# A change to a kernel

A Trainium2 kernel in raw Bass. Each change is traced through the code before it is run; then its result is given, and at the end why.

## The inputs

From the reference program:

~~~python
D_MODEL = 1024
BATCH = 1
SEQ = 256
DEPTH = 2
CHUNK = 64
RMS_EPS = 1e-6
CONV_WIDTH = D_MODEL // 2
SHORT_CONV_K = 3
SB_HEADS = 8
SB_HEAD_DIM = 64
SB_WIDTH = SB_HEADS * SB_HEAD_DIM
Q_BLOCK = 128
EVEN_PROJ = 3 * CONV_WIDTH + 3 * SB_WIDTH
EVEN_MIX = CONV_WIDTH + SB_WIDTH
D_INNER = 2 * D_MODEL
SSM_HEAD_DIM = 64
SSM_HEADS = D_INNER // SSM_HEAD_DIM
SSM_GROUPS = 8
SSM_HPG = SSM_HEADS // SSM_GROUPS
SSM_STATE = 128
SSM_CONV_K = 4
SSM_CONV_DIM = D_INNER + 2 * SSM_GROUPS * SSM_STATE
ODD_PROJ = D_INNER + SSM_CONV_DIM + SSM_HEADS
N_EXPERT_GROUPS = 4
EXPERTS_PER_GROUP = 8
N_EXPERTS = N_EXPERT_GROUPS * EXPERTS_PER_GROUP
TOP_K_EXPERT = 2
EXPERT_FF = 512
MOE_BLOCK = 256
kernel_name = 'hybrid_conv_stickbreak_ssd_hmoe'
~~~

The reference program's inputs, by name, type and shape:

~~~text
x: float32 [1, 256, 1024]
even_w_in: float32 [1, 1024, 3072]
even_conv_w: float32 [1, 3, 512]
even_w_out: float32 [1, 1024, 1024]
odd_in_proj: float32 [1, 1024, 6176]
odd_conv_w: float32 [1, 4, 4096]
odd_conv_b: float32 [1, 4096]
odd_dt_bias: float32 [1, 32]
odd_a_log: float32 [1, 32]
odd_d_skip: float32 [1, 32]
odd_norm_w: float32 [1, 2048]
odd_out_proj: float32 [1, 2048, 1024]
norm_mix: float32 [2, 1024]
norm_ffn: float32 [2, 1024]
router_g_w: float32 [2, 1024, 4]
router_g_b: float32 [2, 4]
router_e_w: float32 [2, 4, 1024, 8]
router_e_b: float32 [2, 4, 8]
expert_w_gate: float32 [2, 32, 1024, 512]
expert_w_up: float32 [2, 32, 1024, 512]
expert_w_down: float32 [2, 32, 512, 1024]
final_norm: float32 [1024]
~~~

## The kernel

This version passes the check below. Parts that the changes do not touch are left out, as marked.

~~~python
from contextlib import ExitStack
import concourse.bass as bass
from concourse import mybir
F32 = mybir.dt.float32
BF16 = mybir.dt.bfloat16
I32 = mybir.dt.int32
ALU = mybir.AluOpType
ACT = mybir.ActivationFunctionType
AX = mybir.AxisListType.X
P = 128
D = 1024
KC = D // P
TT = 2
SEQ = TT * P
EVEN_UNITS = 4
ODD_UNITS = 8
HPG = 4
HD = 64
# ... lines 19 to 24 left out
FF = 512
# ... lines 26 to 31 left out
NORMS = 5
MAXB = SEQ // CAP
EPS = 1e-6
# ... lines 35 to 43 left out
    def link(self, ins):
        ins.then_inc(self.sem, 1)
        self.n += 1
        self.eng.wait_ge(self.sem, self.base + self.n)
SEMS = """
x_in0 x_in1 par_vec par_conv par_head par_row par_wr fnorm_in out_stored
consts_pool
c0_in c1_in c2_in wo_in
# ... lines 52 to 59 stand in the diff
cs_copied cs_out csr_in seg_done decay_done cb_done xst_done xdt_done y_done yz_done yss_done yms_done yguess mix1_done
logits route_d route_e mask_done ranks table_done pos_t pg_done
# ... lines 62 to 64 left out
def trunk_program(nc, x, even_w_in, even_conv_w, even_w_out, odd_in_proj, odd_conv_w, odd_conv_b,
# ... lines 66 to 68 left out
    with ExitStack() as ctx:
# ... lines 70 to 73 left out
        S = {n: ctx.enter_context(nc.semaphore(n)) for n in SEMS}
        h = sb("h", [P, TT, D])
        hs = sb("hs", [P, TT, KC, P])
        hnT = sb("hnT", [P, KC, SEQ])
        w_gu = [sb(f"w_gu{s}", [P, 2, KC, FF]) for s in range(2)]
        w_dn = [sb(f"w_dn{s}", [P, FF // P, D]) for s in range(2)]
# ... lines 80 to 85 stand in the diff
        lower = sb("lower", [P, P])
        strict = sb("strict", [P, P])
        ones = sb("ones", [P, P])
# ... lines 89 to 93 left out
        minus_half = sb("minus_half", [P, TT])
        turned = sb("turned", [NE, NE // QUAD, 2 * QUAD - 1])
        nmix = sb("nmix", [P, 2, KC])
        nffn = sb("nffn", [P, 2, KC])
        conv_raw = sb("conv_raw", [P, P])
        vec_raw = sb("vec_raw", [60, P])
        conv_cols = sb("conv_cols_sb", [P, P])
        vec_cols = sb("vec_cols", [P, 60])
# ... lines 102 to 108 left out
        st = sb("st", [P, 6, TT])
# ... lines 110 to 112 left out
        arena = sb("arena", [P, ARENA])
# ... lines 114 to 117 left out
            def take(*shape, rows=P):
                n = 1
                for k in shape:
                    n *= k
                v = arena[0:rows, at[0]:at[0] + n]
                at[0] += n
                assert at[0] <= limit, at[0]
                if len(shape) == 2:
                    v = v.rearrange("p (a b) -> p a b", a=shape[0])
                if len(shape) == 3:
                    v = v.rearrange("p (a b c) -> p a b c", a=shape[0], b=shape[1])
                return v
            return take
# ... lines 131 to 141 stand in the diff
        sz = [take(2, SEQ) for _ in range(2)]
        xT = [take(2, SEQ) for _ in range(2)]
        bcT = [take(2, SEQ) for _ in range(2)]
# ... lines 145 to 154 left out
        take = carve(XDN)
# ... lines 156 to 174 left out
        ov_first = take(OV_LIST)
        ov_cum, ov_ids, ov_base = take(NE), take(OV_LIST), take(OV_LIST)
# ... lines 177 to 184 stand in the diff
        sums = st[:, 0:4, :].rearrange("p a t -> p (a t)").rearrange("p (t a) -> p t a", t=TT)
        fnorm = hnT[:, 0:4, :].rearrange("p a b -> p (a b)")
        y_out = w_c[0][:, :, :, :].rearrange("p k a b -> p (k a b)").rearrange("p (t d) -> p t d", t=TT)
        acc = ps("acc", [P, 4, 512])
        pa, pb, wa, wb = (ps(n, [P, 512]) for n in ("pa", "pb", "wa", "wb"))
        BANKS = [pa, pb, wa, wb]
        pa2, pb2 = (b[:, :].rearrange("p (a b) -> p a b", a=2) for b in (pa, pb))
        B_ps = pb
        o_B = pa
        XG = pb[:, :].rearrange("p (k s) -> p k s", k=KC // 2)
        o_XG = pb[:, 0:256].rearrange("p (k s) -> p k s", k=KC)
        Y_ps = wb[:, 256:512]
        GU = [b[:, 0:256].rearrange("p (g n) -> p g n", g=2) for b in (wa, pa)]
# ... lines 198 to 204 stand in the diff
        cs_d = nc.dram_tensor("cs_rows", (HEADS, SEQ), F32, kind="Internal").ap()
# ... lines 206 to 222 stand in the diff
                if c < 2:
                    first = u * 256 + (0, XB0)[c]
                    sp_.dma_start(w_c[c][:, :, :, :].rearrange("p k a b -> p k (a b)"),
                                  w_in_o[:, :, first:first + 256]).then_inc((S["c0_in"], S["c1_in"])[c], 16)
                else:
# ... lines 228 to 234 stand in the diff
                    sp_.wait_ge(S["decay_done"], g)
                sp_.dma_start(csr, cs_d[HPG * g:HPG * g + HPG, :].partition_broadcast(P)).then_inc(S["csr_in"], 16)
            def expert_part(l, e, part, after=None):
                s = SLOT[e]
                if after is not None:
                    sp_.wait_ge(S["dn_done" if part == 2 else "gu_done"], after + 1)
                w = (expert_w_gate, expert_w_up, expert_w_down)[part][l, ds(e, 1), :, :]
                if part < 2:
                    sp_.dma_start(w_gu[s][:, part], w.rearrange("a (p k) f -> p (a k) f", k=KC)
                                  ).then_inc((S["gu_in0"], S["gu_in1"], S["gu_in2"])[s], 16)
                else:
                    sp_.dma_start(w_dn[s][:, :, :], w.rearrange("a (j p) n -> p (a j) n", p=P)
                                  ).then_inc((S["dn_in0"], S["dn_in1"], S["dn_in2"])[s], 16)
# ... lines 248 to 264 left out
            def expert_stream(l):
                for e in range(3, NE):
# ... lines 267 to 271 left out
                    for part in range(3):
# ... lines 273 to 295 stand in the diff
            for c in (2, 1, 0):
# ... lines 297 to 303 left out
            for g in range(ODD_UNITS - 1):
# ... lines 305 to 310 left out
                if g + 2 < ODD_UNITS:
                    expert_part(1, (1, 1, 1, 0, 0, 0)[g], g % 3, (NE - 2, NE - 2, NE - 2, NE - 1, NE - 1, NE - 1)[g])
            rows_odd(ODD_UNITS - 1)
            sp_.wait_ge(S["z1_done"], ODD_UNITS)
# ... lines 315 to 321 stand in the diff
            for t in range(TT):
# ... lines 323 to 326 left out
        def _(pool):
            chain = Chain(pool, S["pool_chain"])
# ... lines 329 to 342 left out
            nc.gpsimd.affine_select(out=upper[:, :], in_=ones[:, :], compare_op=ALU.is_ge, fill=0.0,
                                    base=0, pattern=[[1, P]], channel_multiplier=-1)
            nc.gpsimd.affine_select(out=lower[:, :], in_=ones[:, :], compare_op=ALU.is_ge, fill=0.0,
# ... lines 346 to 353 stand in the diff
            chain = Chain(act, S["act_chain"])
            def af(*a, **k):
                return nc.scalar.activation(*a, **k)
            act.preload_act_table_set("natural_log_exp_and_others")
            act.dma_start(nmix[:, :, :], norm_mix.rearrange("l (p k) -> p l k", k=KC)).then_inc(S["par_vec"], 16)
            act.dma_start(conv_raw[:, :], odd_conv_w[0].rearrange("k (t c) -> (k t) c", c=P)).then_inc(S["par_conv"], 16)
            act.dma_start(vec_raw[0:32, :], odd_conv_b[0].rearrange("(t c) -> t c", c=P)).then_inc(S["par_conv"], 16)
            act.dma_start(vec_raw[32:48, :], odd_norm_w[0].rearrange("(t c) -> t c", c=P)).then_inc(S["par_conv"], 16)
            act.dma_start(vec_raw[48:60, :], even_conv_w[0].rearrange("k (t c) -> (k t) c", c=P)).then_inc(S["par_conv"], 16)
            def late_params():
                act.dma_start(nffn[:, :, :], norm_ffn.rearrange("l (p k) -> p l k", k=KC)).then_inc(S["par_wr"], 16)
                for l in range(2):
                    act.dma_start(wr[:, l, :, 0:NG],
                                  router_g_w[l].rearrange("(p k) g -> p k g", k=KC)).then_inc(S["par_wr"], 16)
                    for g in range(NG):
                        act.dma_start(wr[:, l, :, NG + EPG * g:NG + EPG * g + EPG],
                                      router_e_w[l, g].rearrange("(p k) e -> p k e", k=KC)).then_inc(S["par_wr"], 16)
# ... lines 371 to 375 left out
                act.dma_start(wdt[:, :, :], w_in_o[:, :, DT0:DT0 + HEADS]).then_inc(S["par_head"], 16)
# ... lines 377 to 422 stand in the diff
                act.wait_ge(S["att_in"], u + 1)
# ... lines 424 to 447 stand in the diff
                if j == 0:
# ... lines 449 to 453 left out
            def overflow(k):
                act.wait_ge(S["ov_gu"], k + 1)
                af(o_eg, GU[0][:, 0, :], ACT.Exp, scale=-1.0).then_inc(S["ov_exp"], 1)
                act.wait_ge(S["ov_ht"], k + 1)
                af(o_hT, HT_ps, ACT.Copy).then_inc(S["ov_htc"], 1)
                act.wait_ge(S["ov_dn"], k + 1)
                af(o_y, Y_ps, ACT.Copy).then_inc(S["ov_yc"], 1)
            def moe(l):
# ... lines 462 to 467 left out
                af(ee[:, :, 0:5], dd[:, :, 0:5], ACT.Exp).then_inc(S["route_e"], 1)
                act.wait_ge(S["pos_t"], l + 1)
                af(PG, wa[0:NE, :], ACT.Copy).then_inc(S["pg_done"], 1)
                for e in range(NE):
                    E = NE * l + e
                    act.wait_ge(S["gu_done"], E + 1)
                    af(eg, GU[e % 2][:, 0, :], ACT.Exp, scale=-1.0).then_inc(S["gexp"], 1)
# ... lines 475 to 477 left out
                    af(hT, HT_ps, ACT.Copy).then_inc(S["ht_copied"], 1)
# ... lines 479 to 500 left out
            def odd_x(g):
# ... lines 502 to 505 left out
                first_tap(pb2, [g * 2, g * 2 + 1]).then_inc(S["x1_tap"], 1)
# ... lines 507 to 509 left out
            def odd_bc_tap(g):
# ... lines 511 to 513 left out
                first_tap(pa2, [g + 16, g + 24]).then_inc(S["bc_tap"], 1)
# ... lines 515 to 518 left out
            def odd_decay(g):
                act.wait_ge(S["seg_done"], g + 1)
                af(decay[:, 0:2, :, :], decay[:, 0:2, :, :], ACT.Exp)
                af(decay[:, 2, :, :], csr[:, :, P:], ACT.Exp).then_inc(S["decay_done"], 1)
            def odd_rstd(g):
                act.wait_ge(S["yms_done"], g + 1)
                chain.link(af(rg, ms, ACT.Ln))
                af(rg, rg, ACT.Exp, scale=-0.5).then_inc(S["yguess"], 1)
# ... lines 527 to 531 left out
            af(dta, dta, ACT.Ln, bias=one_c[:, :]).then_inc(S["dt_ln"], 1)
            af(w0, alog[:, :], ACT.Exp).then_inc(S["alog_exp"], 1)
            act.wait_ge(S["cum_done"], 1)
            af(csT[:, :], wa[0:HEADS, 0:SEQ], ACT.Copy).then_inc(S["cs_copied"], 1)
# ... lines 536 to 538 left out
            af(w0, dtw, ACT.Exp).then_inc(S["alog_exp"], 1)
# ... lines 540 to 543 left out
            for g in range(ODD_UNITS):
                more = g + 1 < ODD_UNITS
# ... lines 546 to 556 left out
        def _(dve):
            chain = Chain(dve, S["dve_chain"])
            v = nc.vector
            link = chain.link
            def newton(r, x, tmp):
                link(v.tensor_tensor(tmp, r, r, ALU.mult))
# ... lines 563 to 586 stand in the diff
            for m in range(2 * QUAD - 1):
                v.tensor_copy(turned[:, :, m:m + 1], ident[0:NE, (QUAD - 1 - m) % QUAD:NE:QUAD].unsqueeze(2))
            v.memset(ch[:, 0:2], 0.0)
# ... lines 590 to 649 stand in the diff
                    return a.unsqueeze(2).to_broadcast([P, TT, n])
# ... lines 651 to 657 left out
            def route(l):
# ... lines 659 to 673 left out
                v.tensor_tensor(dd[:, :, 4:5], m2.unsqueeze(2), m1.unsqueeze(2), ALU.subtract).then_inc(S["route_d"], 1)
                v.tensor_tensor(mask, oh1, oh2, ALU.add).then_inc(S["mask_done"], 1)
# ... lines 676 to 689 left out
                v.tensor_scalar(pos[:, :, 0:NE], pos[:, :, 0:NE], -1.0, None, ALU.add).then_inc(S["mask_done"], 1)
# ... lines 691 to 816 left out
            v.tensor_tensor(dtv, acc[:, 0:TT, 0:HEADS],
                            dtb[:, :].unsqueeze(1).to_broadcast([P, TT, HEADS]), ALU.add).then_inc(S["dt_pre"], 1)
# ... lines 819 to 826 left out
            v.tensor_tensor(dtw, wb[:, 64:96], csn[:, 0, :], ALU.subtract).then_inc(S["cum_used"], 1)
# ... lines 828 to 835 left out
            def odd_unit(g, p, more):
# ... lines 837 to 879 left out
                v.tensor_scalar(ms, wb[:, 0:SEQ], 1.0 / 256, EPS, ALU.mult, ALU.add).then_inc(S["yms_done"], 1)
                if more:
                    odd_x_silu(g + 1, 1 - p)
                    odd_bc_taps(g + 1)
# ... lines 884 to 890 stand in the diff
                                                 rg, ALU.mult, ALU.mult)
                ins.then_inc(S["mix1_done"], 1)
                if more:
# ... lines 894 to 904 left out
        def _(pe):
            mm = nc.tensor.matmul
            def zero_acc():
                for b in range(4):
                    ins = mm(acc[:, b, :], zero_bf[:, 0:P], zero_bf[:, :], start=True, stop=True,
# ... lines 910 to 917 stand in the diff
                            o = BANKS[b][:, 256 * j + P * t:256 * j + P * t + P]
                            ins = nc.tensor.transpose(o, hs[:, t, 2 * b + j, :], ident[:, :])
                    ins.then_inc(S["hs_t"], 1)
# ... lines 921 to 929 stand in the diff
                return ins
            def project(dst, w, j, used=None):
                for k in range(KC):
                    ins = mm(dst, w[:, k, j, :], hnT[:, k, :], start=(k == 0), stop=(k == KC - 1))
                return ins
            def out_project(m, u):
                pe.wait_ge(S["wo_in"], (u + 1) * 16)
                for t in range(TT):
                    for n in range(4):
                        for j in range(2):
                            ins = mm(acc[:, 2 * t + n // 2, 256 * (n % 2):256 * (n % 2) + 256], m[:, j, P * t:P * t + P],
# ... lines 941 to 1021 stand in the diff
                    pe.wait_ge(S["par_wr"], 15 * 16)
                pe.wait_ge(S["h_part"], 4 * (2 * l + 1))
                by_tile(2 * l + 1, [acc[:, t, 0:NG + NE] for t in range(TT)], wr[:, l]).then_inc(S["logits"], 1)
# ... lines 1025 to 1029 left out
                mm(pb[:, 2 * NE:3 * NE], ones[:, :], mask[:, 1, :], start=False, stop=True).then_inc(S["ranks"], 1)
# ... lines 1031 to 1036 left out
            def rows_of(e, l):
# ... lines 1038 to 1040 left out
                mm(B_ps[:, :], sel, PG, start=True, stop=True).then_inc(S["b_done"], 1)
# ... lines 1042 to 1078 left out
            def overflow(k):
# ... lines 1080 to 1089 left out
                nc.tensor.transpose(HT_ps, o_h, ident[:, :]).then_inc(S["ov_ht"], 1)
# ... lines 1091 to 1103 left out
            def moe(l):
# ... lines 1105 to 1108 left out
                for e in range(NE):
# ... lines 1110 to 1125 left out
                    nc.tensor.transpose(HT_ps, hb, ident[:, :]).then_inc(S["ht_done"], 1)
# ... lines 1127 to 1137 left out
                                overflow(k)
                down_of(l, NE - 1)
# ... lines 1140 to 1159 stand in the diff
            def odd_c(g):
                project(pa[:, SEQ:], w_c[2], 1).then_inc(S["bc_done"], 1)
            transposes(2)
            pe.wait_ge(S["par_head"], 4 * 16)
            pe.wait_ge(S["h_part"], 8)
            by_tile(2, [acc[:, t, 0:HEADS] for t in range(TT)], wdt).then_inc(S["dt_raw"], 1)
# ... lines 1166 to 1171 left out
            mm(wb[:, 64:96], ones[:, :], dta[:, 0, :], start=True, stop=True).then_inc(S["cum_done"], 1)
# ... lines 1173 to 1176 left out
            def odd_scores(g, p):
# ... lines 1178 to 1186 left out
                mm(wa[:, SEQ:384], bt[:, P:], ct[:, P:], start=True, stop=True).then_inc(S["cb_done"], 1)
# ... lines 1188 to 1201 left out
            def odd_ss(g):
                pe.wait_ge(S["yz_done"], g + 1)
                for j in range(2):
                    ins = mm(wb[:, 0:SEQ], ones[:, :], sq[:, j, :], start=(j == 0), stop=(j == 1))
# ... lines 1206 to 1212 stand in the diff
                    odd_c0(g + 1)
                odd_scores(g, p)
                if more:
# ... lines 1216 to 1246 left out
~~~

## The check

Each version is built for the chip and then run in the instruction-level simulator with its race detector on. The run must end, and the outputs must be finite and agree with the reference within bounds. A version can fail by a data race, a semaphore race, a deadlock, NaN or inf, wrong values, a read of memory that it has not written, or a refusal by the build. The simulator fills memory that was never written with NaN and refuses most reads of bytes that still belong to an earlier tile.

## Change 1, to the kernel above

~~~diff
--- before.py
+++ after.py
@@ -52,8 +52,10 @@
 gu_in0 gu_in1 gu_in2 dn_in0 dn_in1 dn_in2
 dve_chain act_chain pool_chain ovf_chain
 conv_raw_t conv_cols
+z_abs x_sq x_ms x_rstd x_hs x_t x_hnt_dve x_hnt_act
+wv_in0 wv_in1 wqk_in0 wqk_in1 wch_in wgb_in we_in
+v_done v_copied qk_done qk_copied gch_done hid_copied ch_done conv_done gb_done gb_used eo
 sum_sq mean_sq rstd hs_dve hs_act hs_t hnt_dve hnt_act h_part oproj_t0 y_ready
-gc_hid hid_copied ch_done gb_q gb_copied q_copied k_v kv_copied conv_done
 z_done z_copied z_log sp_done r_done att_in att_exp att_done av_done av_copied oproj
 dt_raw dt_pre dt_exp dt_ln dt_a cum_done cum_used dtw_done alog_exp
 z1_done z1_exp z1_silu x1_done x1_tap x1_conv x1_exp x1_silu bc_done bc_tap bc_conv bc_exp bc_silu
@@ -80,6 +82,11 @@
         w_x = sb("w_x", [P, 4, 2 * D])
         w_c = [w_x[:, j, :].rearrange("p (k a b) -> p k a b", k=KC, a=2) for j in range(3)]
         w_o = w_x[:, 3, :].rearrange("p (j n) -> p j n", j=2)
+        we_o = w_x[:, :, :].rearrange("p a (b n) -> p (a b) n", n=D)
+        we_qk, we_ch = (w_gu[i][:, :, :, :].rearrange("p a b f -> p (a b f)").rearrange(
+            "p (k a f) -> p k a f", k=KC, a=2) for i in range(2))
+        we_v, we_gb = (w_dn[i][:, :, :].rearrange("p j n -> p (j n)").rearrange("p (k f) -> p k f", k=KC)
+                       for i in range(2))
         w_gu.append(w_x[:, :, :].rearrange("p (g a) (k f) -> p g (a k) f", g=2, k=KC // 2))
         ident = sb("ident", [P, P])
         upper = sb("upper", [P, P])
@@ -131,11 +138,11 @@
         take = carve(XDN)
         qS = [take(SEQ) for _ in range(2)]
         kS = [take(SEQ) for _ in range(2)]
-        vS = [take(TT, P) for _ in range(2)]
-        hidS, gbS, ch = take(SEQ), take(SEQ), take(SEQ + 2)
-        cacc = take(SEQ)
-        zS, lS, sp, att = take(2, 384), take(2, 384), take(2, 384), take(2, 384)
-        mix = [take(2, SEQ) for _ in range(2)]
+        vA = take(TT, 4 * P)
+        hidS, ch = take(SEQ), take(SEQ + 2)
+        zS, lS, sp = take(2, 384), take(2, 384), take(2, 384)
+        att = lS
+        mixA = take(2 * EVEN_UNITS, SEQ)
         take = carve(ARENA)
         mix1 = [take(2, SEQ) for _ in range(2)]
         ez = take(2, SEQ)
@@ -177,8 +184,6 @@
         ov_pairs = hnT[:, 4:8, :].rearrange("p a b -> p (a b)").rearrange("p (i e) -> p i e", e=NE)
         squares = hs[:, :, :, :].rearrange("p t k m -> p t (k m)")
         def norm_parts(n):
-            if n == 0:
-                return [(t, slice(0, D)) for t in range(TT)]
             if n % 2:
                 return [(t, slice(512 * c, 512 * c + 512)) for t in range(TT) for c in range(2)]
             return [(t, slice(256 * c, 256 * c + 256)) for c in range(4) for t in range(TT)]
@@ -198,7 +203,7 @@
         HT_ps = wb[:, 0:P]
         w_in_e = even_w_in[0].rearrange("(p k) (b m) -> p k b m", k=KC, b=6)
         w_in_o = odd_in_proj[0].rearrange("(p k) n -> p k n", k=KC)
-        w_out_e = even_w_out[0].rearrange("(a c) n -> c a n", a=2)
+        w_out_e = even_w_out[0].rearrange("(j c) n -> c j n", c=P)
         w_out_o = odd_out_proj[0].rearrange("(a c) n -> c a n", c=P)
         h_d = x[0].rearrange("(t p) d -> p t d", p=P)
         out_d = out[0].rearrange("(t p) d -> p t d", p=P)
@@ -206,17 +211,6 @@
         block = ctx.enter_context(nc.Block())
         @block.sync
         def _(sp_):
-            def chunk_even(u, c):
-                blocks = (slice(1, 3), slice(0, 4, 3), slice(4, 6))[c]
-                if u:
-                    sp_.wait_ge((S["gc_hid"], S["gb_q"], S["k_v"])[c], u)
-                sp_.dma_start(w_c[c][:, :, :, :], w_in_e[:, :, blocks, P * u:P * u + P]
-                              ).then_inc((S["c0_in"], S["c1_in"], S["c2_in"])[c], 16)
-            def rows_even(u):
-                if u:
-                    sp_.wait_ge(S["oproj"], u)
-                a = w_out_e[P * u:P * u + P]
-                sp_.dma_start(w_o[:, :, :], a).then_inc(S["wo_in"], 16)
             def chunk_odd(u, c):
                 if u:
                     sp_.wait_ge((S["z1_done"], S["x1_done"], S["bc_done"])[c], u)
@@ -228,7 +222,8 @@
                     bc = w_in_o[:, :, BB0:DT0].rearrange("p k (a n) -> p k a n", a=2)
                     sp_.dma_start(w_c[2][:, :, :, :], bc[:, :, :, u * P:u * P + P]).then_inc(S["c2_in"], 16)
             def rows_odd(g):
-                sp_.wait_ge(S["oproj"], g + EVEN_UNITS)
+                if g:
+                    sp_.wait_ge(S["oproj"], g)
                 sp_.dma_start(w_o[:, :, :], w_out_o[:, 2 * g:2 * g + 2, :]).then_inc(S["wo_in"], 16)
             def decay_rows(g):
                 if g:
@@ -273,23 +268,26 @@
                         expert_part(l, e, part, NE * l + previous(e))
             for t in range(TT):
                 sp_.dma_start(h[:, t, :], h_d[:, t, :]).then_inc((S["x_in0"], S["x_in1"])[t], 16)
-            for c in range(3):
-                chunk_even(0, c)
-            rows_even(0)
-            for c in range(3):
-                chunk_even(1, c)
-            for u in range(2, EVEN_UNITS):
-                for c in range(3):
-                    expert_part(0, u - 2, c)
-                    chunk_even(u, c)
-                rows_even(u - 1)
-            rows_even(EVEN_UNITS - 1)
+            for i in range(2):
+                c = slice(256 * i, 256 * i + 256)
+                sp_.dma_start(we_v[:, :, c], w_in_e[:, :, 5, c]).then_inc(S[("wv_in0", "wv_in1")[i]], 16)
+                sp_.dma_start(we_qk[:, :, :, c], w_in_e[:, :, 3:5, c]).then_inc(S[("wqk_in0", "wqk_in1")[i]], 16)
+            sp_.dma_start(we_ch, w_in_e[:, :, 1:3, :]).then_inc(S["wch_in"], 16)
+            sp_.dma_start(we_gb, w_in_e[:, :, 0, :]).then_inc(S["wgb_in"], 16)
+            sp_.dma_start(we_o, w_out_e).then_inc(S["we_in"], 16)
             expert_part(0, 2, 2)
-            sp_.wait_ge(S["gc_hid"], EVEN_UNITS)
-            sp_.wait_ge(S["gb_q"], EVEN_UNITS)
+            sp_.wait_ge(S["v_done"], 2)
+            expert_part(0, 0, 2)
+            sp_.wait_ge(S["qk_done"], EVEN_UNITS)
+            expert_part(0, 0, 0)
+            expert_part(0, 0, 1)
+            sp_.wait_ge(S["gch_done"], EVEN_UNITS)
+            expert_part(0, 1, 0)
+            expert_part(0, 1, 1)
+            sp_.wait_ge(S["gb_done"], 2)
+            expert_part(0, 1, 2)
+            sp_.wait_ge(S["eo"], 4)
             expert_part(0, 2, 0)
-            sp_.wait_ge(S["k_v"], EVEN_UNITS)
-            sp_.wait_ge(S["oproj"], EVEN_UNITS)
             expert_part(0, 2, 1)
             expert_stream(0)
             sp_.wait_ge(S["gu_done"], OV_AT + 1)
@@ -315,7 +313,7 @@
             sp_.wait_ge(S["x1_done"], ODD_UNITS)
             expert_part(1, 2, 0)
             sp_.wait_ge(S["bc_done"], ODD_UNITS)
-            sp_.wait_ge(S["oproj"], EVEN_UNITS + ODD_UNITS)
+            sp_.wait_ge(S["oproj"], ODD_UNITS)
             expert_part(1, 2, 1)
             expert_part(1, 2, 2)
             expert_stream(1)
@@ -346,8 +344,12 @@
                                     base=0, pattern=[[-1, P]], channel_multiplier=1)
             nc.gpsimd.affine_select(out=strict[:, :], in_=ones[:, :], compare_op=ALU.is_gt, fill=0.0,
                                     base=0, pattern=[[1, P]], channel_multiplier=-1).then_inc(S["consts_pool"], 1)
-            for n in range(NORMS):
-                pool.wait_ge(S["mean_sq"], n + 1)
+            for t in range(TT):
+                pool.wait_ge(S["x_ms"], t + 1)
+                nc.gpsimd.tensor_tensor(st[:, 4, t:t + 1], st[:, 5, t:t + 1], minus_half[:, t:t + 1], ALU.pow
+                                        ).then_inc(S["x_rstd"], 1)
+            for n in range(1, NORMS):
+                pool.wait_ge(S["mean_sq"], n)
                 nc.gpsimd.tensor_tensor(st[:, 4, :], st[:, 5, :], minus_half[:, :], ALU.pow).then_inc(S["rstd"], 1)
         @block.scalar
         def _(act):
@@ -377,46 +379,50 @@
                 act.dma_start(skip_row[:, :], odd_d_skip[0].partition_broadcast(P)).then_inc(S["par_head"], 16)
             def norm(n, wcol):
                 for i, (t, cols) in enumerate(norm_parts(n)):
-                    if n == 0:
-                        act.wait_ge((S["x_in0"], S["x_in1"])[t], 16)
-                    else:
-                        act.wait_ge(S["h_part"], 4 * n - 3 + (i if n % 2 else i // TT))
+                    act.wait_ge(S["h_part"], 4 * n - 3 + (i if n % 2 else i // TT))
                     c = cols.start // (cols.stop - cols.start)
                     ins = af(squares[:, t, cols], h[:, t, cols], ACT.Square, accum_out=sums[:, t, c:c + 1])
                 ins.then_inc(S["sum_sq"], 1)
                 if wcol is None:
                     return
-                act.wait_ge(S["rstd"], n + 1)
+                act.wait_ge(S["rstd"], n)
                 af(hs[:, 1, :, :], h[:, 1, :].rearrange("p (q k) -> p k q", k=KC), ACT.Identity,
                    scale=st[:, 4, 1:2]).then_inc(S["hs_act"], 1)
                 for b in (2, 3):
-                    act.wait_ge(S["hs_t"], 4 * n + b + 1)
+                    act.wait_ge(S["hs_t"], 4 * n + b - 3)
                     for j in range(2):
                         k = 2 * b + j
                         af(hnT[:, k, :], BANKS[b][:, 256 * j:256 * j + 256], ACT.Identity,
                            scale=wcol[:, k:k + 1]).then_inc(S["hnt_act"], 1)
-            def even_c0(u):
-                act.wait_ge(S["gc_hid"], u + 1)
+            def even_norm():
+                for t in range(TT):
+                    act.wait_ge((S["x_in0"], S["x_in1"])[t], 16)
+                    af(squares[:, t, :], h[:, t, :], ACT.Square, accum_out=sums[:, t, 0:1]).then_inc(S["x_sq"], 1)
+                act.wait_ge(S["par_vec"], 16)
+                for t, b in ((0, pb), (1, wb)):
+                    act.wait_ge(S["x_t"], 2 * t + 2)
+                    for j in range(4):
+                        ins = af(hnT[:, 4 + j, P * t:P * t + P], b[:, P * j:P * j + P], ACT.Identity,
+                                 scale=nmix[:, 0, 4 + j:5 + j])
+                    ins.then_inc(S["x_hnt_act"], 1)
+            def even_v(i, bank):
+                act.wait_ge(S["v_done"], i + 1)
+                af(vA[:, :, 256 * i:256 * i + 256], bank, ACT.Copy).then_inc(S["v_copied"], 1)
+            def even_qk(u, bank):
+                act.wait_ge(S["qk_done"], u + 1)
+                af(qS[u % 2], bank[:, 0, :], ACT.Copy, scale=HD ** -0.5)
+                af(kS[u % 2], bank[:, 1, :], ACT.Copy).then_inc(S["qk_copied"], 1)
+            def even_hid(u, bank):
+                act.wait_ge(S["gch_done"], u + 1)
                 if u:
                     act.wait_ge(S["ch_done"], u)
-                af(hidS, pa[:, SEQ:2 * SEQ], ACT.Copy).then_inc(S["hid_copied"], 1)
-            def even_c1(u):
-                act.wait_ge(S["gb_q"], u + 1)
-                if u:
-                    act.wait_ge(S["conv_done"], u)
-                af(gbS, pb[:, 0:SEQ], ACT.Copy).then_inc(S["gb_copied"], 1)
-                af(qS[u % 2], pb[:, SEQ:2 * SEQ], ACT.Copy, scale=HD ** -0.5).then_inc(S["q_copied"], 1)
-            def even_c2(u):
-                act.wait_ge(S["k_v"], u + 1)
-                af(kS[u % 2], pa[:, 0:SEQ], ACT.Copy).then_inc(S["kv_copied"], 1)
-                af(vS[u % 2], pa2[:, 1, :].rearrange("p (t d) -> p t d", t=TT), ACT.Copy).then_inc(S["kv_copied"], 1)
+                af(hidS, bank[:, 1, :], ACT.Copy).then_inc(S["hid_copied"], 1)
             def even_attention_scores(u):
+                act.wait_ge(S["z_done"], u + 1)
                 for hh, w in enumerate((wa, wb)):
-                    act.wait_ge(S["z_done"], 2 * u + hh + 1)
-                    ins = af(zS[:, hh, :], w[:, 0:384], ACT.Copy)
-                    ins.then_inc(S["z_copied"], 1)
-                act.wait_ge(S["z_copied"], 2 * u + 2)
-                chain.link(af(lS, zS, ACT.Abs))
+                    ins = af(lS[:, hh, :], w[:, 0:384], ACT.Abs)
+                ins.then_inc(S["z_abs"], 1)
+                act.wait_ge(S["z_abs"], u + 1)
                 chain.link(af(lS, lS, ACT.Exp, scale=-1.0))
                 af(lS, lS, ACT.Ln, bias=one_c[:, :]).then_inc(S["z_log"], 1)
             def even_attention_weights(u):
@@ -424,24 +430,31 @@
                 af(att, att, ACT.Exp).then_inc(S["att_exp"], 1)
             def even_attention_out(u):
                 act.wait_ge(S["av_done"], u + 1)
-                af(mix[u % 2][:, 1, :], wa[:, 0:SEQ], ACT.Copy).then_inc(S["av_copied"], 1)
-            act.wait_ge(S["par_vec"], 16)
-            norm(0, nmix[:, 0, :])
+                af(mixA[:, EVEN_UNITS + u, :], acc[:, 2 + u % 2, 0:SEQ], ACT.Copy).then_inc(S["av_copied"], 1)
+            even_norm()
+            even_v(0, pb2)
+            even_qk(0, pa2)
+            even_qk(1, pb2)
+            even_attention_scores(0)
             late_params()
-            even_c0(0)
-            even_c1(0)
-            even_c2(0)
-            for u in range(EVEN_UNITS):
-                more = u + 1 < EVEN_UNITS
-                even_attention_scores(u)
-                if more:
-                    even_c0(u + 1)
-                even_attention_weights(u)
-                if more:
-                    even_c1(u + 1)
-                even_attention_out(u)
-                if more:
-                    even_c2(u + 1)
+            even_qk(2, pa2)
+            even_attention_weights(0)
+            even_v(1, pb2)
+            even_attention_out(0)
+            even_attention_scores(1)
+            even_qk(3, pa2)
+            even_attention_weights(1)
+            even_hid(0, pb2)
+            even_attention_out(1)
+            even_attention_scores(2)
+            even_hid(1, pa2)
+            even_attention_weights(2)
+            even_attention_out(2)
+            even_attention_scores(3)
+            even_hid(2, pa2)
+            even_attention_weights(3)
+            even_hid(3, pb2)
+            even_attention_out(3)
             def outputs_of(l, e):
                 q, j = divmod(e, QUAD)
                 act.wait_ge(S["dn_done"], NE * l + e + 1)
@@ -563,24 +576,27 @@
                 link(v.tensor_tensor(tmp, tmp, x, ALU.mult))
                 link(v.tensor_scalar(tmp, tmp, -0.5, 1.5, ALU.mult, ALU.add))
             def norm(n, wcol):
-                dve.wait_ge(S["sum_sq"], n + 1)
-                parts = 1 if n == 0 else 2 if n % 2 else 4
+                dve.wait_ge(S["sum_sq"], n)
+                parts = 2 if n % 2 else 4
                 link(v.tensor_reduce(out=st[:, 5, :], in_=sums[:, :, 0:parts], axis=AX, op=ALU.add))
                 v.tensor_scalar(st[:, 5, :], st[:, 5, :], 1.0 / D, EPS, ALU.mult, ALU.add).then_inc(S["mean_sq"], 1)
-                dve.wait_ge(S["rstd"], n + 1)
+                dve.wait_ge(S["rstd"], n)
                 if wcol is None:
                     return
                 v.tensor_scalar(hs[:, 0, :, :], h[:, 0, :].rearrange("p (q k) -> p k q", k=KC),
                                 st[:, 4, 0:1], None, ALU.mult).then_inc(S["hs_dve"], 1)
                 for b in (0, 1):
-                    dve.wait_ge(S["hs_t"], 4 * n + b + 1)
+                    dve.wait_ge(S["hs_t"], 4 * n + b - 3)
                     v.tensor_tensor(hnT[:, 2 * b:2 * b + 2, :], BANKS[b][:, :].rearrange("p (a b) -> p a b", a=2),
                                     wcol[:, 2 * b:2 * b + 2].unsqueeze(2).to_broadcast([P, 2, SEQ]),
                                     ALU.mult).then_inc(S["hnt_dve"], 1)
             def residual_mixer(l):
                 for t in range(TT):
-                    dve.wait_ge((S["oproj_t0"], S["oproj"])[t], (EVEN_UNITS, EVEN_UNITS + ODD_UNITS)[l])
+                    if l:
+                        dve.wait_ge((S["oproj_t0"], S["oproj"])[t], ODD_UNITS)
                     for n in range(2):
+                        if l == 0:
+                            dve.wait_ge(S["eo"], 2 * t + n + 1)
                         v.tensor_tensor(h[:, t, 512 * n:512 * n + 512], h[:, t, 512 * n:512 * n + 512],
                                         acc[:, 2 * t + n, :], ALU.add).then_inc(S["h_part"], 1)
             dve.wait_ge(S["consts_pool"], 1)
@@ -590,60 +606,86 @@
             v.memset(ov_tot[:, :], 0.0)
             v.memset(table[:, 0:1], 0).then_inc(S["ov_done"], 1)
             v.memset(cnt[:, 0:1], 0.0).then_inc(S["comb_part"], 4)
-            dve.wait_ge(S["conv_raw_t"], 1)
-            v.tensor_copy(conv_cols[:, :], pa[:, 0:P]).then_inc(S["conv_cols"], 1)
-            v.tensor_copy(vec_cols[:, :], pa[:, P:P + 60]).then_inc(S["conv_cols"], 1)
-            dve.wait_ge(S["conv_cols"], 2)
-            def even_ch(u):
-                dve.wait_ge(S["hid_copied"], u + 1)
-                v.tensor_tensor(ch[:, 2:], pa[:, 0:SEQ], hidS, ALU.mult).then_inc(S["ch_done"], 1)
-                dve.wait_ge(S["ch_done"], u + 1)
-            def even_conv(u):
+            def even_norm():
+                for t in range(TT):
+                    dve.wait_ge(S["x_sq"], t + 1)
+                    v.tensor_scalar(st[:, 5, t:t + 1], sums[:, t, 0:1], 1.0 / D, EPS, ALU.mult, ALU.add
+                                    ).then_inc(S["x_ms"], 1)
+                for t in range(TT):
+                    dve.wait_ge(S["x_rstd"], t + 1)
+                    v.tensor_scalar(hs[:, t, :, :], h[:, t, :].rearrange("p (q k) -> p k q", k=KC),
+                                    st[:, 4, t:t + 1], None, ALU.mult).then_inc(S["x_hs"], 1)
+                dve.wait_ge(S["par_vec"], 16)
+                for t, b in ((0, pa), (1, wa)):
+                    dve.wait_ge(S["x_t"], 2 * t + 1)
+                    v.tensor_tensor(hnT[:, 0:4, P * t:P * t + P], b[:, :].rearrange("p (a b) -> p a b", a=4),
+                                    nmix[:, 0, 0:4].unsqueeze(2).to_broadcast([P, 4, P]),
+                                    ALU.mult).then_inc(S["x_hnt_dve"], 1)
+            def conv_columns():
+                dve.wait_ge(S["conv_raw_t"], 1)
+                v.tensor_copy(conv_cols[:, :], acc[:, 3, 0:P]).then_inc(S["conv_cols"], 1)
+                v.tensor_copy(vec_cols[:, :], acc[:, 3, P:P + 60]).then_inc(S["conv_cols"], 1)
+                dve.wait_ge(S["conv_cols"], 2)
+            def even_conv(u, bank):
                 def tap(k):
                     return vec_cols[:, 48 + 4 * k + u:49 + 4 * k + u]
-                link(v.tensor_scalar(cacc, ch[:, 2:], tap(2), None, ALU.mult))
-                link(v.scalar_tensor_tensor(cacc, ch[:, 1:1 + SEQ], tap(1), cacc, ALU.mult, ALU.add))
-                link(v.scalar_tensor_tensor(cacc, ch[:, 0:SEQ], tap(0), cacc, ALU.mult, ALU.add))
-                dve.wait_ge(S["gb_copied"], u + 1)
-                if u >= 2:
-                    dve.wait_ge(S["oproj"], u - 1)
-                v.tensor_tensor(mix[u % 2][:, 0, :], cacc, gbS, ALU.mult).then_inc(S["conv_done"], 1)
+                if u:
+                    dve.wait_ge(S["conv_done"], u)
+                dve.wait_ge(S["hid_copied"], u + 1)
+                v.tensor_tensor(ch[:, 2:], bank[:, 0, :], hidS, ALU.mult).then_inc(S["ch_done"], 1)
+                dve.wait_ge(S["ch_done"], u + 1)
+                m = mixA[:, u, :]
+                link(v.tensor_scalar(m, ch[:, 2:], tap(2), None, ALU.mult))
+                link(v.scalar_tensor_tensor(m, ch[:, 1:1 + SEQ], tap(1), m, ALU.mult, ALU.add))
+                v.scalar_tensor_tensor(m, ch[:, 0:SEQ], tap(0), m, ALU.mult, ALU.add).then_inc(S["conv_done"], 1)
+            def even_gate(i, bank):
+                dve.wait_ge(S["gb_done"], i + 1)
+                dve.wait_ge(S["conv_done"], 2 * i + 2)
+                m = mixA[:, 2 * i:2 * i + 2, :]
+                v.tensor_tensor(m, m, bank, ALU.mult).then_inc(S["gb_used"], 1)
             def diag(a):
                 return a.rearrange("p h (b l) -> p h b l", l=P)
             def even_softplus(u):
+                dve.wait_ge(S["z_abs"], u + 1)
+                for hh, w in enumerate((wa, wb)):
+                    ins = v.tensor_copy(zS[:, hh, :], w[:, 0:384])
+                ins.then_inc(S["z_copied"], 1)
+                dve.wait_ge(S["z_copied"], u + 1)
                 dve.wait_ge(S["z_log"], u + 1)
                 if u:
                     dve.wait_ge(S["r_done"], 2 * u)
                 link(v.scalar_tensor_tensor(sp, zS, 0.0, lS, ALU.max, ALU.add))
                 for hh in range(2):
                     d = diag(sp)[:, hh, 0:3:2, :]
-                    ins = v.tensor_tensor(d, d, strict[:, :].unsqueeze(1).to_broadcast([P, 2, P]), ALU.mult)
-                    ins.then_inc(S["sp_done"], 1)
-            def even_weights_in(u):
-                for hh, w in enumerate((wa, wb)):
+                    v.tensor_tensor(d, d, strict[:, :].unsqueeze(1).to_broadcast([P, 2, P]), ALU.mult
+                                    ).then_inc(S["sp_done"], 1)
+            def even_weights(u):
+                for hh in range(2):
                     dve.wait_ge(S["r_done"], 2 * u + hh + 1)
-                    ins = v.tensor_tensor(att[:, hh, :], zS[:, hh, :], w[:, 0:384], ALU.subtract)
+                    ins = v.tensor_tensor(att[:, hh, :], zS[:, hh, :], acc[:, hh, 0:384], ALU.subtract)
                 link(ins)
                 v.tensor_scalar(att, att, 0.0, None, ALU.min).then_inc(S["att_in"], 1)
-            def even_weights_mask(u):
                 dve.wait_ge(S["att_exp"], u + 1)
                 for hh in range(2):
                     d = diag(att)[:, hh, 0:3:2, :]
                     v.tensor_tensor(d, d, strict[:, :].unsqueeze(1).to_broadcast([P, 2, P]), ALU.mult
                                     ).then_inc(S["att_done"], 1)
-            dve.wait_ge(S["par_vec"], 16)
-            norm(0, nmix[:, 0, :])
-            even_ch(0)
-            even_conv(0)
-            for u in range(EVEN_UNITS):
-                more = u + 1 < EVEN_UNITS
-                even_softplus(u)
-                if more:
-                    even_ch(u + 1)
-                even_weights_in(u)
-                even_weights_mask(u)
-                if more:
-                    even_conv(u + 1)
+            even_norm()
+            conv_columns()
+            even_softplus(0)
+            even_weights(0)
+            even_softplus(1)
+            even_weights(1)
+            even_softplus(2)
+            even_conv(0, pb2)
+            even_weights(2)
+            even_conv(1, pa2)
+            even_softplus(3)
+            even_gate(0, pb2)
+            even_weights(3)
+            even_conv(2, pa2)
+            even_conv(3, pb2)
+            even_gate(1, pa2)
             residual_mixer(0)
             def one_hot_first(dst, src, m, n, tmp):
                 def col(a):
@@ -884,7 +926,8 @@
                 dve.wait_ge(S["yguess"], g + 1)
                 newton(rg, ms, rt)
                 link(v.tensor_tensor(rg, rg, rt, ALU.mult))
-                dve.wait_ge(S["oproj"], g + EVEN_UNITS - 1)
+                if g > 1:
+                    dve.wait_ge(S["oproj"], g - 1)
                 for j in range(2):
                     n = 32 + 2 * g + j
                     ins = v.scalar_tensor_tensor(mix1[p][:, j, :], yz[:, j, :], vec_cols[:, n:n + 1],
@@ -910,8 +953,8 @@
                              skip_group_check=True)
                 return ins
             def transposes(n):
-                pe.wait_ge(S["hs_dve"], n + 1)
-                pe.wait_ge(S["hs_act"], n + 1)
+                pe.wait_ge(S["hs_dve"], n)
+                pe.wait_ge(S["hs_act"], n)
                 for b in range(4):
                     for j in range(2):
                         for t in range(TT):
@@ -921,9 +964,9 @@
             def by_tile(n, dst, w):
                 for b in range(4):
                     if b < 2:
-                        pe.wait_ge(S["hnt_dve"], 2 * n + b + 1)
+                        pe.wait_ge(S["hnt_dve"], 2 * n + b - 1)
                     else:
-                        pe.wait_ge(S["hnt_act"], 4 * n + 2 * b - 2)
+                        pe.wait_ge(S["hnt_act"], 4 * n + 2 * b - 6)
                     for k in (2 * b, 2 * b + 1):
                         for t in range(TT):
                             ins = mm(dst[t], hnT[:, k, P * t:P * t + P], w[:, k, :], start=(k == 0), stop=(k == KC - 1))
@@ -941,81 +984,125 @@
                                      w_o[:, j, 256 * n:256 * n + 256], start=False, stop=False, skip_group_check=True)
                     ins.then_inc((S["oproj_t0"], S["oproj"])[t], 1)
             pe.wait_ge(S["consts_pool"], 1)
-            pe.wait_ge(S["par_conv"], 64)
-            nc.tensor.transpose(pa[:, 0:P], conv_raw[:, :], ident[:, :])
-            nc.tensor.transpose(pa[:, P:P + 60], vec_raw[:, :], ident[0:60, 0:60]).then_inc(S["conv_raw_t"], 1)
-            zero_acc()
-            pe.wait_ge(S["conv_cols"], 2)
-            transposes(0)
-            pe.wait_ge(S["hnt_dve"], 2)
-            pe.wait_ge(S["hnt_act"], 4)
-            def even_c0(u):
-                pe.wait_ge(S["c0_in"], 16 * (u + 1))
+            for t in range(TT):
+                pe.wait_ge(S["x_hs"], t + 1)
+                for b in range(2):
+                    for j in range(4):
+                        ins = nc.tensor.transpose(BANKS[2 * t + b][:, P * j:P * j + P], hs[:, t, 4 * b + j, :],
+                                                  ident[:, :])
+                    ins.then_inc(S["x_t"], 1)
+            def even_v(i, bank):
+                pe.wait_ge(S[("wv_in0", "wv_in1")[i]], 16)
+                for t in range(TT):
+                    if i == 0:
+                        pe.wait_ge(S["x_hnt_dve"], t + 1)
+                        pe.wait_ge(S["x_hnt_act"], t + 1)
+                    for k in range(KC):
+                        ins = mm(bank[:, t, :], hnT[:, k, P * t:P * t + P], we_v[:, k, 256 * i:256 * i + 256],
+                                 start=(k == 0), stop=(k == KC - 1))
+                ins.then_inc(S["v_done"], 1)
+            def even_pair(u, bank, w, done):
+                for a in range(2):
+                    ins = project(bank[:, a, :], w[:, :, a:a + 1, P * u:P * u + P], 0)
+                ins.then_inc(done, 1)
+            def even_qk(u, bank):
+                pe.wait_ge(S[("wqk_in0", "wqk_in1")[u // 2]], 16)
+                even_pair(u, bank, we_qk, S["qk_done"])
+            def even_gch(u, bank):
+                if u == 0:
+                    pe.wait_ge(S["wch_in"], 16)
+                even_pair(u, bank, we_ch, S["gch_done"])
+            def even_gb(i, bank):
+                if i == 0:
+                    pe.wait_ge(S["wgb_in"], 16)
+                for a in range(2):
+                    c = P * (2 * i + a)
+                    ins = project(bank[:, a, :], we_gb[:, :, c:c + P].unsqueeze(2), 0)
+                ins.then_inc(S["gb_done"], 1)
+            def even_scores(u):
+                pe.wait_ge(S["qk_copied"], u + 1)
                 if u:
-                    pe.wait_ge(S["kv_copied"], 2 * u)
-                project(pa[:, 0:SEQ], w_c[0], 0)
-                project(pa[:, SEQ:], w_c[0], 1).then_inc(S["gc_hid"], 1)
-            def even_c1(u):
-                pe.wait_ge(S["c1_in"], 16 * (u + 1))
-                if u:
-                    pe.wait_ge(S["q_copied"], u)
-                project(pb[:, 0:SEQ], w_c[1], 0)
-                project(pb[:, SEQ:], w_c[1], 1).then_inc(S["gb_q"], 1)
-            def even_c2(u):
-                pe.wait_ge(S["c2_in"], 16 * (u + 1))
-                pe.wait_ge(S["ch_done"], u + 1)
-                project(pa[:, 0:SEQ], w_c[2], 0)
-                for t in range(TT):
-                    for k in range(KC):
-                        ins = mm(pa[:, SEQ + P * t:SEQ + P * t + P], hnT[:, k, P * t:P * t + P], w_c[2][:, k, 1, :],
-                                 start=(k == 0), stop=(k == KC - 1))
-                ins.then_inc(S["k_v"], 1)
-            def even_scores(u):
-                pe.wait_ge(S["kv_copied"], 2 * u + 2)
-                pe.wait_ge(S["q_copied"], u + 1)
-                if u:
-                    pe.wait_ge(S["av_copied"], u)
+                    pe.wait_ge(S["z_copied"], u)
                 q, k = qS[u % 2], kS[u % 2]
                 for hh, w in enumerate((wa, wb)):
                     r = slice(HD * hh, HD * hh + HD)
                     mm(w[:, 0:SEQ], k[r, 0:P], q[r, :], start=True, stop=True)
-                    mm(w[:, SEQ:SEQ + P], k[r, P:SEQ], q[r, P:SEQ], start=True, stop=True).then_inc(S["z_done"], 1)
+                    ins = mm(w[:, SEQ:SEQ + P], k[r, P:SEQ], q[r, P:SEQ], start=True, stop=True)
+                ins.then_inc(S["z_done"], 1)
             def even_suffix(u):
                 pe.wait_ge(S["sp_done"], 2 * u + 2)
-                pe.wait_ge(S["z_copied"], 2 * u + 2)
-                for hh, w in enumerate((wa, wb)):
-                    mm(w[:, 0:384], lower[:, :], sp[:, hh, :], start=True, stop=False, skip_group_check=True)
-                    mm(w[:, P:SEQ], ones[:, :], sp[:, hh, SEQ:], start=False, stop=True,
+                if u:
+                    pe.wait_ge(S["att_in"], u)
+                for hh in range(2):
+                    mm(acc[:, hh, 0:384], lower[:, :], sp[:, hh, :], start=True, stop=False, skip_group_check=True)
+                    mm(acc[:, hh, P:SEQ], ones[:, :], sp[:, hh, SEQ:], start=False, stop=True,
                        skip_group_check=True).then_inc(S["r_done"], 1)
             def even_values(u):
                 pe.wait_ge(S["att_done"], 2 * u + 2)
-                vv = vS[u % 2]
+                pe.wait_ge(S["v_copied"], u // 2 + 1)
+                if u > 1:
+                    pe.wait_ge(S["av_copied"], u - 1)
                 for hh in range(2):
-                    o = wa[HD * hh:HD * hh + HD, :]
-                    c = slice(HD * hh, HD * hh + HD)
-                    mm(o[:, 0:SEQ], vv[:, 0, c], att[:, hh, 0:SEQ], start=True, stop=False, skip_group_check=True)
-                    ins = mm(o[:, P:SEQ], vv[:, 1, c], att[:, hh, SEQ:], start=False, stop=True,
+                    o = acc[HD * hh:HD * hh + HD, 2 + u % 2, :]
+                    c = slice(P * u + HD * hh, P * u + HD * hh + HD)
+                    mm(o[:, 0:SEQ], vA[:, 0, c], att[:, hh, 0:SEQ], start=True, stop=False, skip_group_check=True)
+                    ins = mm(o[:, P:SEQ], vA[:, 1, c], att[:, hh, SEQ:], start=False, stop=True,
                              skip_group_check=True)
                 ins.then_inc(S["av_done"], 1)
-            def even_out(u):
-                pe.wait_ge(S["conv_done"], u + 1)
-                pe.wait_ge(S["av_copied"], u + 1)
-                out_project(mix[u % 2], u)
-            even_c0(0)
-            even_c1(0)
-            even_c2(0)
-            for u in range(EVEN_UNITS):
-                more = u + 1 < EVEN_UNITS
-                even_scores(u)
-                if more:
-                    even_c0(u + 1)
-                even_suffix(u)
-                if more:
-                    even_c1(u + 1)
-                even_values(u)
-                if more:
-                    even_c2(u + 1)
-                even_out(u)
+            def even_out():
+                pe.wait_ge(S["we_in"], 16)
+                pe.wait_ge(S["av_copied"], EVEN_UNITS)
+                order = (4, 5, 6, 7, 0, 1, 2, 3)
+                for t in range(TT):
+                    for n in range(4):
+                        for j in order:
+                            if t == 0 and n == 0 and j == 0:
+                                pe.wait_ge(S["gb_used"], 1)
+                            if t == 0 and n == 0 and j == 2:
+                                pe.wait_ge(S["gb_used"], 2)
+                            ins = mm(acc[:, 2 * t + n // 2, 256 * (n % 2):256 * (n % 2) + 256],
+                                     mixA[:, j, P * t:P * t + P], we_o[:, j, 256 * n:256 * n + 256],
+                                     start=(j == order[0]), stop=(j == order[-1]), skip_group_check=True)
+                        if n % 2:
+                            ins.then_inc(S["eo"], 1)
+            even_v(0, pb2)
+            pe.wait_ge(S["par_conv"], 64)
+            nc.tensor.transpose(acc[:, 3, 0:P], conv_raw[:, :], ident[:, :])
+            nc.tensor.transpose(acc[:, 3, P:P + 60], vec_raw[:, :], ident[0:60, 0:60]).then_inc(S["conv_raw_t"], 1)
+            even_qk(0, pa2)
+            pe.wait_ge(S["v_copied"], 1)
+            even_qk(1, pb2)
+            even_scores(0)
+            even_qk(2, pa2)
+            even_suffix(0)
+            pe.wait_ge(S["qk_copied"], 2)
+            even_v(1, pb2)
+            even_values(0)
+            even_scores(1)
+            pe.wait_ge(S["qk_copied"], 3)
+            even_qk(3, pa2)
+            even_suffix(1)
+            pe.wait_ge(S["v_copied"], 2)
+            even_gch(0, pb2)
+            pe.wait_ge(S["conv_cols"], 2)
+            even_values(1)
+            even_scores(2)
+            pe.wait_ge(S["qk_copied"], 4)
+            even_gch(1, pa2)
+            even_suffix(2)
+            pe.wait_ge(S["ch_done"], 1)
+            even_gb(0, pb2)
+            even_values(2)
+            even_scores(3)
+            pe.wait_ge(S["ch_done"], 2)
+            even_gch(2, pa2)
+            even_suffix(3)
+            pe.wait_ge(S["gb_used"], 1)
+            even_gch(3, pb2)
+            even_values(3)
+            pe.wait_ge(S["ch_done"], 3)
+            even_gb(1, pa2)
+            even_out()
             def route(l):
                 transposes(2 * l + 1)
                 if l == 0:
@@ -1140,20 +1227,20 @@
                 combine_of(l, NE // QUAD - 1)
             moe(0)
             def odd_c0(g):
-                pe.wait_ge(S["c0_in"], g * 16 + 16 * (EVEN_UNITS + 1))
+                pe.wait_ge(S["c0_in"], g * 16 + 16)
                 pe.wait_ge(S["bc_silu"], max(g, 1))
                 if g:
                     pe.wait_ge(S["z1_silu"], g)
                 project(pa[:, 0:SEQ], w_c[0], 0)
                 project(pa[:, SEQ:], w_c[0], 1).then_inc(S["z1_done"], 1)
             def odd_c1(g):
-                pe.wait_ge(S["c1_in"], g * 16 + 16 * (EVEN_UNITS + 1))
+                pe.wait_ge(S["c1_in"], g * 16 + 16)
                 if g:
                     pe.wait_ge(S["x1_silu"], g)
                 project(pb[:, 0:SEQ], w_c[1], 0)
                 project(pb[:, SEQ:], w_c[1], 1).then_inc(S["x1_done"], 1)
             def odd_b(g):
-                pe.wait_ge(S["c2_in"], g * 16 + 16 * (EVEN_UNITS + 1))
+                pe.wait_ge(S["c2_in"], g * 16 + 16)
                 if g:
                     pe.wait_ge(S["z1_silu"], g + 1)
                 project(pa[:, 0:SEQ], w_c[2], 0)
@@ -1206,7 +1293,7 @@
                 ins.then_inc(S["yss_done"], 1)
             def odd_out(g, p):
                 pe.wait_ge(S["mix1_done"], g + 1)
-                out_project(mix1[p], g + EVEN_UNITS)
+                out_project(mix1[p], g)
             for g in range(ODD_UNITS):
                 p, more = g % 2, g + 1 < ODD_UNITS
                 if more:
~~~

### Trace

1. Hunks in order.
   - SEMS: adds `x_*`, the weight-arrival names, `v_done`, `qk_done`, `gch_done`, `gb_done`, `eo`, `z_abs`; drops `gc_hid`, `gb_q`, `k_v` and relatives.
   - Views: `we_o` over `w_x`; `we_qk`, `we_ch` over `w_gu[0..1]`; `we_v`, `we_gb` over `w_dn[0..1]`.
   - Arena: `vA`, `mixA`, `att = lS`; `gbS`, `cacc`, `vS`, `mix` go.
   - `norm_parts` loses n=0; `w_out_e` becomes `c j n`.
   - SP: whole-layer loads, new expert prefetch waits, `oproj` thresholds less 4.
   - Pool: per-tile `pow`, then norms 1..4.
   - ACT, DVE: new `even_norm`, new even phase, shifted counts.
   - PE: scores in wa/wb, suffix in acc 0/1, values in acc 2/3, projections in pa/pb, `even_out`; odd counts lowered.

2. Arena sum below XDN, in fp32 elements. Old: 1024+512+512+258+256+3072+1024 = 6658. New: q/k 1024, vA 1024, hidS 256, ch 258, zS/lS/sp 2304, mixA 2048, total 6914. The region grows by 256 elements, 1 KiB. `assert at[0] <= limit` guards it, but XDN's value is left out, so this stays a small open risk. Arena itself does not grow.

3. Weight views. `w_gu[i]` holds 2·8·512 = 8192 elements and `(k a f)` is 8·2·512; `w_dn[i]` is 4096 = 8·512; `w_x` is 8192 = 8·1024. Blocks of `w_in_e` were gc=1, hid=2, gb=0, q=3, k=4, v=5. The new loads take 5 for v, 3:5 for q/k, 1:3 for gc/hid and 0 for gb. `w_out_e` rows 0..511 give j 0..3 (conv) and 512..1023 give j 4..7, which match `mixA[:, u]` and `mixA[:, EVEN_UNITS + u]`.

4. Do expert prefetches overwrite live weights? `expert_part(0, 0, 2)` over `we_v` follows `v_done` 2. `w_gu[0]` follows `qk_done` 4, `w_gu[1]` follows `gch_done` 4, and `w_dn[1]` follows `gb_done` 2. `w_gu[2]` over `we_o` follows `eo` 4, which comes from t=1, n=3, the last matmul. Each of the experts 0, 1, 2 still gets its three parts once. Closed.

5. First norm. `squares` aliases `hs`: DVE writes `hs[:, t]` after `x_rstd` t+1, which follows `x_ms` t+1 and so `x_sq` t+1. The Square junk is therefore finished. `sums[:, t, 0:1]` is flat index 0 or 4, both written. PE increments `x_t` 1 (pa), 2 (pb), 3 (wa), 4 (wb); DVE waits 1 and 3, ACT 2 and 4. No bank is shared. `hnT` k 0..3 comes from DVE and 4..7 from ACT, with matching `nmix` columns. `even_v(0, pb2)` waits for both counters at t+1, so pb has been read before it is written; pa is free as well, and wa/wb after t=1.

6. PE bank reuse, pa/pb.
   - `even_qk(1, pb2)` follows `v_copied` 1.
   - `even_qk(2, pa2)` follows `even_scores(0)`'s `qk_copied` 1.
   - `even_v(1, pb2)` follows `qk_copied` 2; `even_qk(3, pa2)` follows 3; `even_gch(0, pb2)` follows `v_copied` 2; `even_gch(1, pa2)` follows `qk_copied` 4.
   - `even_gb(0, pb2)` follows `ch_done` 1, after both the hid copy and the product.
   - `even_gch(2, pa2)` follows `ch_done` 2, `even_gch(3, pb2)` follows `gb_used` 1, `even_gb(1, pa2)` follows `ch_done` 3.
   
   The DVE banks agree: conv 0 pb, 1 pa, gate 0 pb, conv 2 pa, 3 pb, gate 1 pa. ACT's copies name the same banks.

7. Is wa/wb read by two engines at once? ACT's Abs ends with `z_abs` u+1; DVE waits for that before `tensor_copy(zS...)`. PE's next scores wait for `z_copied` u. ACT reads wa, then wb, with one increment on the last; the Trainium skill gives ScalarE a strict FIFO queue. `z_done` sits on the last matmul of two row tiles, and the skill's tensor-engine page says matmuls finish in program order. Closed.

8. q/k buffers. `even_qk(2)` on ACT rewrites `qS[0]` after `even_attention_scores(0)` waited for `z_done` 1. `even_qk(3)` rewrites `qS[1]` after `z_done` 2.

9. `att = lS`: can Abs of unit 1 overwrite weights still being multiplied? ACT's `even_attention_out(0)` waits for `av_done` 1 before `even_attention_scores(1)`. The same order holds for units 2 and 3. Inside a unit, DVE reads `lS` into `sp` and links before it writes `att`. `sp` of u waits for `r_done` 2u. `zS` is written and read on DVE with `z_copied` waited for.

10. acc banks. Suffix u writes 0/1 after `att_in` u, when DVE has read unit u-1. DVE reads bank 0 after `r_done` 2u+1 while PE may write bank 1, a different bank. Values u writes 2+u%2 after `av_copied` u-1 for u>1. The conv transposes use bank 3; `conv_cols` 2 precedes values(1), the first values in bank 3. Values' two heads write partitions 0..63 and 64..127, so one `start` does not clear the other's bits.

11. `even_out`. Two 256-column groups share each bank with `start=True` each. Does the second clear the first's sum? The n loop is outside j, so group n=0 has ended before n=1 starts, and the skill's PSUM page says `first_mm` clears bits, not data. `av_copied` 4 implies `att_in` 4 and free banks 0..3. j=0,1 are guarded by `gb_used` 1 and j=2,3 by 2. DVE's residual waits for `eo` 1, 2, 3, 4, one finished bank each.

12. Conv. `ch` is rewritten after `conv_done` u; `hidS` after `ch_done` u. `m` is linked through its two read-backs, and the gate waits for `conv_done` 2i+2. `vec_cols` follows the `conv_cols` 2 wait. Each gate or product has only one PSUM input.

13. Cycle check.
    - Units 0/1: ACT's v(1) needs PE v(1), which needs only `qk_copied` 2. Scores(1) needs `z_copied` 1, given before DVE waits for `z_log` 1.
    - Unit 2: DVE softplus(2) needs `z_abs` 3. ACT reaches it after hid(0) and out(1); PE issues gch(0) and values(1) before scores(2). ACT hid(1) needs `ch_done` 1, given by conv(0) ahead of DVE weights(2). PE gb(0) needs the same.
    - Unit 3: ACT hid(2) needs gch(2), which needs `ch_done` 2 from conv(1), ahead of softplus(3). Gate(0) needs gb(0), already issued. PE's suffix(3), then `gb_used` 1, are met before weights(3) must finish.
    - Tail: ACT hid(3) needs `ch_done` 3. DVE gives it in conv(2) after weights(3), which needs `att_exp` 4, and ACT issued that before hid(3). Conv(3) then gets `hid_copied` 4, and gate(1) gets `gb_done` 2.
    
    No cycle.

14. Shifted counts. For n=1, `hs_t` waits are b+1, `hnt_dve` b+1, `hnt_act` 2 and 4, `mean_sq`, `rstd` and `sum_sq` 1. For n=2, `hs_t` is 5+b. All match. Odd: `c*_in` g·16+16, `wo_in` (g+1)·16, `oproj` g. `mix1[0]` at g=2 waits for `oproj` 1, its last reader. `rows_odd(0)` has lost its wait; its call is in left-out lines, and the printed order places `gu_done` OV_AT+1 after the expert stream. `even_out` had ended before `eo` 4, much earlier on SP. Odd projection with `start=False` needs zeroed acc; route already overwrote acc before, so that zeroing belongs to the left-out odd prologue, not the removed call.

15. Weighing. The riskiest new access is Abs into `lS` while it doubles as `att`, closed by `act.wait_ge(S["av_done"], u + 1)` preceding each next Abs. What remains is the unseen XDN limit, 256 elements more, and unseen absolute waits on renumbered semaphores. No printed line yields a fault, so the forecast is a pass.

Verdict before the run: it passes the check (chance of passing: 84 in 100).

### Result

The version passed the check. It also gave the right result on a Trainium2 chip.

## Why change 1 passed

A near version failed with a data race:

~~~text
RaceCondition: Single-core race (core 0)
WRITE(arena) without proper synchronization with prior op READ(arena) which is DVE instruction #72, but this WRITE is only synchronized with DVE instructions through #71.
[cut]
~~~

From that version to this one:

~~~diff
--- before.py
+++ after.py
@@ -630,4 +630,6 @@
                 def tap(k):
                     return vec_cols[:, 48 + 4 * k + u:49 + 4 * k + u]
+                if u:
+                    dve.wait_ge(S["conv_done"], u)
                 dve.wait_ge(S["hid_copied"], u + 1)
                 v.tensor_tensor(ch[:, 2:], bank[:, 0, :], hidS, ALU.mult).then_inc(S["ch_done"], 1)
~~~

The weak point is `ch`, one buffer reused by all four convolution units. In `even_conv` the last tap reads `ch[:, 0:SEQ]` and is not linked; it only increments `conv_done`. The next unit's product writes `ch[:, 2:]`. In this version `dve.wait_ge(S["conv_done"], u)` stands before that write.

The other waits do not cover it. `hid_copied` u+1 goes back through ACT to `ch_done` u, which the product increments before the taps. For units 0 to 1 and 1 to 2, linked instructions of `even_weights` or `even_softplus` come in between. `even_conv(2, pa2)` and `even_conv(3, pb2)` are adjacent, so nothing there waits for the last tap of unit 2.

The near version lacks only those two lines. Its message names a write to `arena` against a read by DVE #72, synchronized only through #71. Likely #72 is unit 2's last tap, #71 the linked tap before it, and the write unit 3's product; the message does not name the writer.

The rule, from the message, is that on DVE a later write such as this one must be ordered after the earlier read's completion, by a wait or an explicit drain; the added wait, on DVE for a DVE read, shows that this holds within one engine. The Trainium skill's Vector page measures same-engine read-after-write without a semaphore. The near version on a chip: not run.

The trace in hindsight. The forecast was right. Step 12 decided it, with "`ch` is rewritten after `conv_done` u", though it did not see that units 2 and 3 are the pair that needs the wait. Step 13 is false in one detail: it says that PE's v(1) needs only `qk_copied` 2, but `even_v(1, pb2)` also waits for `wv_in1` and stands in PE's order behind `even_suffix(0)`, which waits for `sp_done` 2. This makes no cycle, since DVE gives `sp_done` 2 from `z_log` 1, which ACT gives before v(1). The pass settles the doubts of steps 2 and 14: the left-out XDN limit holds 6914 elements, and the hidden absolute waits and the odd zeroing agree. Step 14's account of the zeroing was inferred from left-out lines. Step 4 also rested on unseen lines: the slot table and the third `w_dn` buffer, into which `expert_part(0, 2, 2)` is loaded with no printed wait.

To carry over. When a change reorders units that share one scratch buffer, find the pair of units that run back to back on the same engine, and check that the next write waits for the last unlinked read, not only for the write that preceded it.
